# A change to a kernel

A Trainium2 kernel in Tile. Each change is traced through the code before it is run; then its result is given, and at the end why.

## The inputs

From the reference program:

~~~python
D_MODEL = 1024
BATCH = 1
SEQ = 512
DEPTH = 2
DEC_BATCH = 8
DEC_SEQ = 16
PAST_LEN = 512
CHUNK = 64
HEAD_DIM = 64
EPS = 1e-6
A_HEADS = 8
A_WIDTH = A_HEADS * HEAD_DIM
SB_BLOCK = 128
B_HEADS = 4
B_DK = 64
B_DV = 128
B_KW = B_HEADS * B_DK
B_VW = B_HEADS * B_DV
B_GATE_RANK = 16
B_GATE_TEMP = 16.0
GLA_CHUNK = 64
C_HEADS = 16
C_WIDTH = C_HEADS * HEAD_DIM
C_LEFT_CHUNKS = 8
C_WINDOW = C_LEFT_CHUNKS * CHUNK
REL_MIN = -(CHUNK - 1)
REL_MAX = 128
N_REL = REL_MAX - REL_MIN + 1
D_FF = -(-8 * D_MODEL // (3 * 256)) * 256
N_AB = (DEPTH + 1) // 2
N_C = DEPTH // 2
AB_IN = 3 * A_WIDTH + 2 * B_KW + B_VW + B_GATE_RANK + B_VW
AB_OUT = A_WIDTH + B_VW
kernel_name = "hybrid_stickbreak_gla_chunkband_stream_step"
_first_inputs = setup_inputs
_narrow_inputs = setup_inputs
~~~

The reference program's inputs, by name, type and shape:

~~~text
x_prompt: float32 [1, 512, 1024]
x_sample: float32 [8, 16, 1024]
cache_a_k: float32 [1, 8, 512, 8, 64]
cache_a_v: float32 [1, 8, 512, 8, 64]
state_b: float32 [1, 8, 4, 64, 128]
cache_c_k: float32 [1, 8, 512, 16, 64]
cache_c_v: float32 [1, 8, 512, 16, 64]
norm_mix_g: float32 [2, 1024]
norm_ffn_g: float32 [2, 1024]
w_in_ab: float32 [1, 1024, 3088]
w_gate_b: float32 [1, 16, 256]
b_gate_b: float32 [1, 256]
norm_gla_g: float32 [1, 512]
w_out_ab: float32 [1, 1024, 1024]
w_qkv_c: float32 [1, 1024, 3072]
rel_bias_c: float32 [1, 16, 192]
w_out_c: float32 [1, 1024, 1024]
w_ffn_gate: float32 [2, 1024, 2816]
w_ffn_up: float32 [2, 1024, 2816]
w_ffn_down: float32 [2, 2816, 1024]
norm_final_g: float32 [1024]
~~~

## The kernel

This version passes the check below. Parts that the changes do not touch are left out, as marked.

~~~python
from contextlib import ExitStack, contextmanager, nullcontext
import concourse.bass as bass
import concourse.tile as tile
from concourse import mybir
from concourse.masks import make_identity
from concourse._compat import with_exitstack
F32 = mybir.dt.float32
F32R = mybir.dt.float32r
BF16 = mybir.dt.bfloat16
I32 = mybir.dt.int32
AF = mybir.ActivationFunctionType
ALU = mybir.AluOpType
PSUM = bass.MemoryType.PSUM
P = 128
D = 1024
NB = 5
NT = NB * P
SEQ = 512
DB = 8
DS = 16
PAST = 512
HD = 64
AH = 8
BH = 4
CH = 16
DFF = 2816
EPS = 1e-6
NEG = -1.0e30
BIG = 3.4028234e38
N5 = 18
NKR = 4
NKT = 2
NVR = 5
NWS = 6
NW5 = 6
NQK = 4
NRAW = 2
NGT = 6
NHL = 4
TAIL = 4
ORDER = "V0 P0 G0 P1 K0 V1 M0 P2 K1 R0 M1 R2 P3 R1 R3"
MPRI = 50000
WHEN = ((20, 20, 20, 20), (4, 8, 12, 15))
BANKS = ((3, 2), (4, 1))
KTA = "bbbb"
KTC = "baba"
GROUPS = (6, 6, 6, 4)
FIRST = -1000000
LOGSET = "natural_log_exp_and_others"
# ... lines 50 to 58 left out
):
    nc = tc.nc
    const = ctx.enter_context(tc.tile_pool(name="const", bufs=1))
    pool = ctx.enter_context(tc.tile_pool(name="pool", bufs=1))
    small = ctx.enter_context(tc.tile_pool(name="small", bufs=4))
    pps = ctx.enter_context(tc.tile_pool(name="pps", bufs=3, space=PSUM))
# ... lines 65 to 67 left out
    def mixer_pools(na, nb):
        with tc.tile_pool(name="mix", bufs=1, reuse_waits="tile") as m:
            pools["stage"] = m
            with tc.tile_pool(name="pza", bufs=na, space=PSUM, reuse_waits="tile") as a:
                with tc.tile_pool(name="pzb", bufs=nb, space=PSUM, reuse_waits="tile") as b:
                    banks.update(za=a, zb=b)
                    yield
    @contextmanager
    def ffn_pools():
        with tc.tile_pool(name="ffn", bufs=1, reuse_waits="tile") as m:
            pools["stage"] = m
            with tc.tile_pool(name="pf", bufs=5, space=PSUM, reuse_waits="tile") as a:
                banks.update(za=a, zb=a)
                yield
    def tagged(tag, bufs, where="all"):
        def f(shape, name, dt=F32):
            return pools[where].tile(shape, dt, tag=tag, bufs=bufs, name=name)
        return f
    t5 = tagged("t5", N5)
    kr_ = tagged("kr", NKR, "stage")
    kt_ = tagged("kt", NKT, "stage")
    vr_ = tagged("vr", NVR, "stage")
    ws = tagged("ws", NWS)
# ... lines 91 to 97 left out
    gt_ = tagged("gt", NGT, "stage")
    u2_ = tagged("u2", 5, "stage")
    sm_ = tagged("sm", 4, "stage")
    def pp(shape, name="pp"):
        return pps.tile(shape, F32, tag="pp", name=name)
    def za(shape, name="za"):
        return banks["za"].tile(shape, F32, tag="za", name=name)
    def zb(shape, name="zb"):
        return banks["zb"].tile(shape, F32, tag="zb", name=name)
    MM = nc.tensor.matmul
    base = [0]
    @contextmanager
    def priority(p):
        old = tc.cur_priority
        if old >= 0:
            base[0] = old
        tc.cur_priority = p
        yield
        tc.cur_priority = old
    @contextmanager
    def plain():
        old = tc.cur_priority
        tc.cur_priority = base[0]
        yield
        tc.cur_priority = old
    ident = const.tile([P, P], F32, name="ident")
    make_identity(nc, ident)
    identb = const.tile([P, P], BF16, name="identb")
    nc.vector.tensor_copy(identb, ident)
    mask_a = const.tile([P, P], BF16, name="mask_a")
# ... lines 128 to 132 left out
    mean_w = const.tile([P, P], F32, name="mean_w")
    nc.gpsimd.memset(mean_w, 1.0 / 128.0)
    eps_t = const.tile([P, 1], F32, name="eps_t")
    nc.gpsimd.memset(eps_t, EPS)
    gm = const.tile([P, 4, 8], F32, name="gm")
    def load_g(i):
        src = (norm_mix_g, norm_ffn_g)[i % 2][i // 2]
        nc.sync.dma_start(gm[:, i, :], src.rearrange("(c p) -> p c", p=P))
    for i in range(1, 4):
        load_g(i)
    ggla = const.tile([P, 4], F32, name="ggla")
    nc.sync.dma_start(ggla, norm_gla_g[0].rearrange("(c p) -> p c", p=P))
    bgate = const.tile([P, 2], F32, name="bgate")
    nc.sync.dma_start(bgate, b_gate_b[0].rearrange("(c p) -> p c", p=P))
    wgate = const.tile([DS, 256], F32, name="wgate")
    nc.sync.dma_start(wgate, w_gate_b[0])
    def make_gla_masks(ch, nm):
        hi = const.tile([P, P], F32, name=f"hi{nm}")
        lo = const.tile([P, P], F32, name=f"lo{nm}")
# ... lines 152 to 166 left out
    rowm = const.tile([P, DB], F32, name="rowm")
# ... lines 168 to 177 left out
    def x_rows(src_p, src_s, b):
        return src_p[0, b * P:(b + 1) * P, :] if b < 4 else src_s
    last_exp = []
    def rstd_of(xt, sb=None):
        ss = small.tile([P, 2], F32, tag="ss", name="ss")
# ... lines 183 to 185 left out
        v = small.tile([P, 1], F32, tag="rv", name="rv")
        r = small.tile([P, 1], F32, tag="rr", name="rr")
        a = small.tile([P, 1], F32, tag="ra", name="ra")
        V = nc.vector
# ... lines 190 to 195 left out
    def norm_block(xt, gi, hT, b, sb=None, bank=None):
        r = rstd_of(xt, sb)
        for i in range(2):
            tp = (bank or za)([P, 4, P], "tp")
            h = (sb or ws)([P, 512], "h")
            (nc.vector, nc.gpsimd)[i].tensor_scalar(h, xt[i], r, -0.5, op0=ALU.mult, op1=ALU.mult)
            for j in range(4):
                nc.tensor.transpose(tp[:, j, :], h[:, j * P:(j + 1) * P], ident)
            for j in range(4):
                c = 4 * i + j
                if len(hT) == 4:
                    d = hT[c // 2][:, c % 2, b * P:(b + 1) * P]
                    if j % 2:
                        nc.vector.tensor_scalar(d, tp[:, j, :], gm[:, gi, c:c + 1], None, op0=ALU.mult)
                    else:
                        nc.scalar.activation(d, tp[:, j, :], AF.Copy, scale=gm[:, gi, c:c + 1])
                    continue
                H = hT[c][:, 0, b * P:(b + 1) * P]
                L = hT[c][:, 1, b * P:(b + 1) * P]
                g = gm[:, gi, c:c + 1]
                nc.scalar.activation(H, tp[:, j, :], AF.Copy, scale=g)
                nc.vector.scalar_tensor_tensor(
                    L, tp[:, j, :], g, H.bitcast(F32), op0=ALU.mult, op1=ALU.subtract)
    def new_hT(nm):
        return [t5([P, 2, NT], f"{nm}{c}", F32R) for c in range(8)]
    def new_fT(nm):
        return [t5([P, 2, NT], f"{nm}{c}") for c in range(4)]
    def load_raw(src, kc, n, name="raw"):
        raw = pool.tile([P, kc, n], F32, tag="raw", bufs=NRAW, name=name)
        nc.sync.dma_start(raw, src.rearrange("(k p) n -> p k n", p=P))
        return raw
    def split(rawv, kc, n):
        H = pool.tile([P, kc, n], F32R, tag="wh", bufs=NHL, name="wh")
        L = pool.tile([P, kc, n], F32R, tag="wl", bufs=NHL, name="wl")
        nc.scalar.copy(H, rawv)
        nc.vector.tensor_sub(L, rawv, H.bitcast(F32))
        return H, L
    def proj_ws(W, c0, hT, evac, n=P):
        raw = load_raw(W[:, c0:c0 + n], 8, n)
        ps = []
        HL = [split(raw[:, 4 * q:4 * q + 4, :], 4, n) for q in range(2)]
        def half(i):
            s = slice(320 * i, 320 * i + 320)
            ps.append(pp([n, 320], f"pw{i}"))
            for k in range(8):
                H, L = HL[k // 4]
                MM(ps[i], lhsT=H[:, k % 4, :], rhs=hT[k][:, 0, s], start=(k == 0), stop=False)
                MM(ps[i], lhsT=H[:, k % 4, :], rhs=hT[k][:, 1, s], start=False, stop=False)
                MM(ps[i], lhsT=L[:, k % 4, :], rhs=hT[k][:, 0, s], start=False, stop=(k == 7))
# ... lines 245 to 247 left out
    def proj_as(l, W, c0, n, lhs, evac, tail=1):
        K = len(lhs)
        ps = [pp([P, n], "pn") for _ in range(3)] + [za([P, n], "pn") for _ in range(2)]
        HL = []
        kr = 2 if n > 340 else 3
        def mms(b, k):
            bs = slice(b * P, (b + 1) * P)
            H, L = HL[k]
            MM(ps[b], lhsT=lhs[k][:, 0, bs], rhs=H, start=(k == 0), stop=False)
            MM(ps[b], lhsT=lhs[k][:, 0, bs], rhs=L, start=False, stop=False)
            MM(ps[b], lhsT=lhs[k][:, 1, bs], rhs=H, start=False, stop=(k == K - 1))
        for k0 in range(0, K, kr):
            m = min(kr, K - k0)
            raw = load_raw(W[k0 * P:(k0 + m) * P, c0:c0 + n], m, n)
            for k in range(k0, k0 + m):
                H, L = split(raw[:, k - k0:k - k0 + 1, :], 1, n)
# ... lines 264 to 271 left out
    def proj_as2(W, c0, n, hT, evac, by_block=False, early=False):
        ps = [pp([P, 2, 256], "pm") for _ in range(3)]
        HL = []
        def mms(b, q):
            bs = slice(b * P, (b + 1) * P)
            d = ps[b // 2][:, b % 2, :n]
            H, L = HL[q]
            for i in range(2):
                k = 2 * q + i
                MM(d, lhsT=hT[k][:, 0, bs], rhs=H[:, i, :],
                   start=(k == 0 and b % 2 == 0), stop=False)
                MM(d, lhsT=hT[k][:, 0, bs], rhs=L[:, i, :], start=False, stop=False)
                MM(d, lhsT=hT[k][:, 1, bs], rhs=H[:, i, :], start=False,
                   stop=(k == 7 and (b % 2 == 1 or b == NB - 1)))
        for k0 in (0, 4):
            with priority(2 * FIRST + 1000) if early else nullcontext():
                raw = load_raw(W[k0 * P:(k0 + 4) * P, c0:c0 + n], 4, n)
            for q in range(2):
                HL.append(split(raw[:, 2 * q:2 * q + 2, :], 2, n))
                if not by_block:
                    for b in range(NB):
                        mms(b, k0 // 2 + q)
# ... lines 294 to 298 left out
    def evac_q(dst, bd):
        def f(ps):
            n1 = SEQ - 320
            for s, src in ((slice(0, 320), ps[0]), (slice(320, SEQ), ps[1][:, :n1])):
                H = dst[:, 0, s]
                nc.scalar.activation(H, src, AF.Copy, scale=0.125)
                nc.vector.scalar_tensor_tensor(
                    dst[:, 1, s], src, 0.125, H.bitcast(F32), op0=ALU.mult, op1=ALU.subtract)
            sv = ps[1][:, n1:].rearrange("p (b t) -> p b t", t=DS)
            for h in range(2):
                r = slice(64 * h, 64 * h + 64)
                nc.scalar.activation(bd[r, :, h, :], sv[r], AF.Copy, scale=0.125)
        return f
    def evac_k(dst, kfd, kout_p, kout_s, hp):
        def f(ps):
            n1 = SEQ - 320
            kf = kf_([P, SEQ], "kf")
            for s, src in ((slice(0, 320), ps[0]), (slice(320, SEQ), ps[1][:, :n1])):
                nc.scalar.copy(kf[:, s], src)
            nc.scalar.copy(kfd, ps[1][:, n1:])
            nc.scalar.copy(dst[:, 0, :], kf)
            nc.vector.tensor_sub(dst[:, 1, :], kf, dst[:, 0, :].bitcast(F32))
            kn = kf_([P, NB, P], "kn")
            with priority(2 * FIRST):
# ... lines 323 to 328 left out
                nc.vector.tensor_copy(kn[:, 4, :], tp2)
            cs = slice(hp * P, (hp + 1) * P)
            nc.gpsimd.dma_start(
                kout_p.rearrange("(b p) h d -> p b (h d)", p=P)[:, :, cs], kn[:, :4, :])
# ... lines 333 to 335 left out
    def stick_break(n, z, out):
        l = ws([P, n], "l")
        nc.scalar.activation(l, z, AF.Abs)
        nc.scalar.activation(l, l, AF.Exp, scale=-1.0)
        nc.scalar.activation(l, l, AF.Ln, bias=1.0)
        nc.vector.scalar_tensor_tensor(l, z, 0.0, l, op0=ALU.max, op1=ALU.add)
        nc.vector.tensor_tensor_scan(l[:, ::-1], l[:, ::-1], l[:, ::-1], 0.0,
                                     op0=ALU.add, op1=ALU.bypass)
        out = l if out is None else out
        nc.vector.tensor_sub(out, z, l)
        nc.scalar.activation(out, out, AF.Exp)
        return out
    def softmax(n, z, out, bias):
        s = ws([P, n], "s") if out is None else out
        m = small.tile([P, 1], F32, tag="m", name="m")
        tot = small.tile([P, 1], F32, tag="tot", name="tot")
        nc.vector.tensor_tensor_reduce(out=s, in0=z, in1=bias, op0=ALU.add, op1=ALU.max,
                                       scale=1.0, scalar=-BIG, accum_out=m)
        nc.vector.tensor_scalar(m, m, -1.0, None, op0=ALU.mult)
        nc.scalar.activation(s, s, AF.Exp, bias=m, accum_out=tot)
        nc.vector.reciprocal(tot, tot)
        nc.vector.tensor_scalar(s, s, tot, None, op0=ALU.mult)
        return s
    def attend_prompt(qT, kT, v, c0, odst, weights, mask):
        for b in range(4):
            n = (b + 1) * P
            bs = slice(b * P, n)
            wTs, zs = [], []
            for h in range(2):
                z = za([P, 512], "z")
                r = slice(64 * h, 64 * h + 64)
                MM(z[:, :n], lhsT=qT[r, 0, bs], rhs=kT[r, 0, :n], start=True, stop=False)
                MM(z[:, :n], lhsT=qT[r, 0, bs], rhs=kT[r, 1, :n], start=False, stop=False)
                MM(z[:, :n], lhsT=qT[r, 1, bs], rhs=kT[r, 0, :n], start=False, stop=not mask)
                if mask:
                    MM(z[:, bs], lhsT=identb, rhs=mask_a, start=False, stop=True)
# ... lines 372 to 376 left out
                if h == 0:
                    nc.scalar.copy(wT, zv)
                else:
                    nc.vector.tensor_copy(wT, zv)
                wTs.append(wT)
                zs.append(z)
            o = zs[0][:, :P]
            for j in range(b + 1):
# ... lines 385 to 388 left out
    def new_key_scores(qbd, kfs, mask):
        zp = zb([P, DB, DS], "znp")
        for b in range(DB):
            for p in range(4):
                MM(zp[32 * p:32 * p + 32, b, :], lhsT=qbd[:, p, b].rearrange("p h t -> p (h t)"),
                   rhs=kfs[:, p, b * DS:(b + 1) * DS], start=True, stop=True, tile_position=(0, 32 * p))
        zn = znew_([P, DB, DS], "zn")
        if mask is None:
            nc.vector.tensor_copy(zn, zp)
        else:
            nc.vector.tensor_tensor(zn, zp, mask.unsqueeze(1).to_broadcast([P, DB, DS]), op=ALU.add)
        return zn
    def attend_sample(ck, cv, b, cs, qbd, zn, vnew, weights, oS, kttp):
        def rows(src):
            return src[0, b].rearrange("(j p) h d -> p j (h d)", p=P)[:, :, cs]
        vr = vp([P, 4, 512], "vr")
        with plain():
            nc.sync.dma_start(vr, rows(cv))
        z = za([P, 512], "zs")
        for j in range(4):
            kr = kr_([P, 512], "kr")
            with plain():
                nc.sync.dma_start(kr, rows(ck)[:, j, :])
            tp = (zb if kttp[j] == "b" else za)([P, 4, P], "kttp")
            for p in range(4):
                nc.tensor.transpose(tp[:, p, :], kr[:, p * P:(p + 1) * P], ident)
            kt = kt_([P, 4, P], "kt")
            if j % 2:
                nc.vector.tensor_copy(kt, tp)
            else:
                nc.scalar.copy(kt, tp)
            for p in range(4):
                MM(z[32 * p:32 * p + 32, j * P:(j + 1) * P], lhsT=qbd[:, p, b].rearrange("p h t -> p (h t)"),
                   rhs=kt[:, p, :], start=True, stop=True, tile_position=(0, 32 * p))
        zs = ws([P, 528], "zsb")
        nc.scalar.copy(zs[:, :512], z)
        nc.gpsimd.tensor_copy(zs[:, 512:], zn[:, b, :])
        w = weights(zs)
        wn = w5([P, DB, DS], "wn")
        nc.gpsimd.memset(wn, 0.0)
        nc.gpsimd.tensor_copy(wn[:, b, :], w[:, 512:528])
        wT = ws([P, 4, P], "wTs")
        wT4 = w5([P, P], "wT4")
        for j in range(4):
            nc.tensor.transpose(z[:, j * P:(j + 1) * P], w[:, j * P:(j + 1) * P], ident)
        nc.scalar.copy(wT, z.rearrange("p (j t) -> p j t", t=P))
        nc.tensor.transpose(z[:, 0:P], wn.rearrange("p b t -> p (b t)"), ident)
        nc.scalar.copy(wT4, z[:, 0:P])
        o = z[:, P:2 * P]
        for j in range(NB):
            vj = vr[:, j, :] if j < 4 else vnew
            wj = wT[:, j, :] if j < 4 else wT4
            for p in range(4):
                MM(o[32 * p:32 * p + 32, :], lhsT=wj[:, 32 * p:32 * p + 32], rhs=vj[:, p * P:(p + 1) * P],
# ... lines 443 to 447 left out
        for h in range(2):
            r = slice(64 * h, 64 * h + 64)
            nc.vector.tensor_copy(oS[r, :, b * DS:(b + 1) * DS], ot[r, :, h, :])
    oH, oL = [], []
    def load_x(src, b):
        t = qk([P, D], "x") if b < 4 else t5([P, D], "x")
        nc.sync.dma_start(t, src)
        return [t[:, :512], t[:, 512:]]
    def out_split(src, i, s):
        H = oH[i][:, :, s]
        nc.scalar.copy(H, src)
        nc.vector.tensor_sub(oL[i][:, :, s], src, H.bitcast(F32))
    def out_prompt(W, xt, gi, hT, when):
        for u in range(4):
            with priority(when[u]):
                us = slice(256 * u, 256 * u + 256)
                ps = [pp([P, 2, 256], "po") for _ in range(2)]
                HL = []
                for k0 in (0, 4):
                    raw = load_raw(W[k0 * P:(k0 + 4) * P, us], 4, 256)
                    for q in range(2):
                        HL.append(split(raw[:, 2 * q:2 * q + 2, :], 2, 256))
                for b2 in range(2):
                    for q in range(4):
                        H, L = HL[q]
                        for b in (2 * b2, 2 * b2 + 1):
                            bs = slice(b * P, (b + 1) * P)
                            d = ps[b2][:, b % 2, :]
                            for i in range(2):
                                oHc, oLc = oH[q][:, i, bs], oL[q][:, i, bs]
                                MM(d, lhsT=oHc, rhs=H[:, i, :], start=(q == 0 and i == 0 and b % 2 == 0), stop=False)
                                MM(d, lhsT=oHc, rhs=L[:, i, :], start=False, stop=False)
                                MM(d, lhsT=oLc, rhs=H[:, i, :], start=False, stop=(q == 3 and i == 1 and b % 2 == 1))
                    for b in (2 * b2, 2 * b2 + 1):
                        x = xt[b][u // 2][:, 256 * (u % 2):256 * (u % 2) + 256]
                        nc.vector.tensor_add(x, x, ps[b2][:, b % 2, :])
                        if u == 3:
                            norm_block(xt[b], gi, hT, b, kf_, pp)
    def out_sample(W, x4, gi, hT):
        ps = [za([P, 512], "ps"), zb([P, 512], "ps")]
        for u in range(2):
            for k in range(8):
                raw = kr_([P, 1, 512], "raws")
                nc.sync.dma_start(raw[:, 0, :], W[k * P:(k + 1) * P, 512 * u:512 * u + 512])
                H, L = split(raw, 1, 512)
                H, L = H[:, 0, :], L[:, 0, :]
                oHc, oLc = oH[k // 2][:, k % 2, SEQ:], oL[k // 2][:, k % 2, SEQ:]
                MM(ps[u], lhsT=oHc, rhs=H, start=(k == 0), stop=False)
                MM(ps[u], lhsT=oHc, rhs=L, start=False, stop=False)
                MM(ps[u], lhsT=oLc, rhs=H, start=False, stop=(k == 7))
            nc.vector.tensor_add(x4[u], x4[u], ps[u])
        norm_block(x4, gi, hT, 4)
    def mixer_end(W, oT, oS, xsrc, gi, hT, sample, when):
        for half in (oH, oL):
            half[:] = [t5([P, 2, NT], "oHL", F32R) for _ in range(4)]
        for i in range(4):
            out_split(oT[i], i, slice(0, SEQ))
        xt = [load_x(xsrc(b), b) for b in range(4)]
        sample()
        out_prompt(W, xt, gi, hT, when)
        xt.append(load_x(xsrc(4), 4))
        for i in range(4):
            out_split(oS[:, 2 * i:2 * i + 2, :], i, slice(SEQ, NT))
        out_sample(W, xt[4], gi, hT)
        return xt
    def operand(fT):
        n1, n2 = slice(0, 320), slice(320, NT)
        out = {}
        def block(nm, srcs):
            xs = []
            for kp in range(2):
                x = t5([P, 2, 2, 320], f"x{nm}", F32R)
                nc.scalar.copy(x[:, :, 0, :], srcs[kp])
                nc.vector.tensor_sub(x[:, :, 1, :], srcs[kp], x[:, :, 0, :].bitcast(F32))
                xs.append(x)
            out[nm] = [[xs[k // 2][:, k % 2, i, :] for k in range(4)] for i in range(2)]
        def comb(a, b):
            r = []
            for kp in range(2):
                t = ws([P, 2, 320], "xs")
                nc.vector.tensor_sub(t, a[kp], b[kp])
                r.append(t)
            return r
        b11 = [fT[kp][:, :, n1] for kp in range(2)]
        b21 = [fT[2 + kp][:, :, n1] for kp in range(2)]
        b12 = [fT[kp][:, :, n2] for kp in range(2)]
        b22 = [fT[2 + kp][:, :, n2] for kp in range(2)]
        block("b21", b21)
        block("b11", b11)
        t3 = comb(b22, b12)
        block("t3", t3)
        t1 = comb(b12, b11)
        t2 = comb(b22, t1)
        block("t2", t2)
        block("b22", b22)
        block("t1", t1)
        block("t4", comb(b21, t2))
        return out
    def fast_pair(W, c0, X, out):
        r = [pool.tile([P, 4, 256], F32, tag="raw", bufs=NRAW, name="raw"),
             pools["stage"].tile([P, 4, 256], F32, tag="rawf", bufs=2, name="raw")]
        for k in range(2):
            nc.sync.dma_start(r[k], W[512 * k:512 * k + 512, c0:c0 + 256].rearrange("(k p) n -> p k n", p=P))
        A = [[r[k][:, :, P * m:P * m + P] for k in range(2)] for m in range(2)]
        def product(ps, a, x, first=True):
            H, L = split(a, 4, P)
            for k in range(4):
                f = dict(skip_group_check=True)
                MM(ps, lhsT=H[:, k, :], rhs=X[x][0][k], start=(first and k == 0), stop=False, **f)
                MM(ps, lhsT=H[:, k, :], rhs=X[x][1][k], start=False, stop=False, **f)
                MM(ps, lhsT=L[:, k, :], rhs=X[x][0][k], start=False, stop=(k == 3), **f)
        def weights(a, b, op):
            t = sm_([P, 4, P], "sw")
            nc.gpsimd.tensor_tensor(t, a, b, op=op)
            return t
        st = {}
        def copy(ps):
            t = u2_([P, 320], "u2")
            nc.scalar.copy(t, ps)
            return t
        def head():
            st["Y"] = Y = pp([P, 320], "py")
            product(Y, A[0][1], "b21")
            st["X"] = Z = za([P, 320], "px")
            product(Z, A[0][0], "b11")
            st["P"] = copy(Z)
        def body():
            Z = st["X"]
            out(0, 0, st["Y"], st["P"])
            st["Q"] = Q = za([P, 320], "pq")
            s3 = weights(A[0][0], A[1][0], ALU.subtract)
            product(Q, s3, "t3")
            s1 = weights(A[1][0], A[1][1], ALU.add)
            s2 = weights(s1, A[0][0], ALU.subtract)
            product(Z, s2, "t2", False)
            q7 = copy(Q)
            st["U"] = copy(Z)
            Y = pp([P, 320], "py")
            s4 = weights(A[0][1], s2, ALU.subtract)
            product(Y, s4, "b22")
            product(Z, s1, "t1", False)
            out(0, 1, Z, copy(Y))
            out(1, 1, Z, q7)
        def tail():
            product(st["Q"], A[1][1], "t4", False)
            out(1, 0, st["Q"], st["U"])
        return head, body, tail
    def ffn(l, xt, fT, after):
        X = operand(fT)
        c0, silu = 0, []
        for gi, G in enumerate(GROUPS):
            gT, mats = [], []
            for c in range(c0, c0 + G, 2):
                gt = [(t5 if gi % 2 == 0 and c == c0 else gt_)([P, 2, NT], "gT", F32R) for _ in range(2)]
                gT += gt
                sg = [ws([P, 2, 320], "sg") for _ in range(2)]
                def out_g(m, n, a, b, sg=sg, done=[0, 0]):
                    nc.vector.tensor_add(sg[m][:, n, :], a, b)
                    done[m] += 1
                    if done[m] == 2:
                        with tc.issue_after(last_exp[0].ins):
                            silu.append(nc.scalar.activation(sg[m], sg[m], AF.Silu))
                def out_u(m, n, a, b, sg=sg, gt=gt, up=[None, None]):
                    if up[m] is None:
                        up[m] = ws([P, 2, 320], "up")
                    nc.vector.tensor_add(up[m][:, n, :], a, b)
                    g = gt[m].rearrange("p i (n t) -> p i n t", n=2)
                    s = sg[m][:, n, :]
                    nc.vector.tensor_mul(s, s, up[m][:, n, :])
                    nc.scalar.copy(g[:, 0, n, :], s)
                    nc.vector.tensor_sub(g[:, 1, n, :], s, g[:, 0, n, :].bitcast(F32))
                for w, o in ((w_ffn_gate, out_g), (w_ffn_up, out_u)):
                    mats.append(fast_pair(w[l], c * P, X, o))
            for i, (head, body, tail) in enumerate(mats):
                if i == 0 or not (gi == 0 and i == 1):
                    head()
                if gi == 0 and i == 0:
                    mats[1][0]()
                if i:
                    mats[i - 1][2]()
                body()
            mats[-1][2]()
            if gi == len(GROUPS) - 1:
                with tc.issue_after(silu[-1].ins):
                    nc.scalar.preload_act_table_set(LOGSET)
            for half in range(2):
                last = half == 1 and gi == len(GROUPS) - 1
                def ev(b, ps):
                    nc.vector.tensor_add(xt[b][half], xt[b][half], ps)
                    if last:
                        after(b)
                proj_as(l, w_ffn_down[l][c0 * P:(c0 + G) * P, :], 512 * half, 512, gT, ev,
                        tail=TAIL if last else 1)
            c0 += G
    stack = ExitStack()
    stack.enter_context(mixer_pools(*BANKS[0]))
    nc.scalar.preload_act_table_set(LOGSET)
    with priority(2 * FIRST):
        x0 = [load_x(x_rows(x_prompt, xs_flat, 0), 0)]
        load_g(0)
        x0.append(load_x(x_rows(x_prompt, xs_flat, 1), 1))
    with priority(2 * FIRST + 2000):
        x0 += [load_x(x_rows(x_prompt, xs_flat, b), b) for b in range(2, NB)]
    hT = new_hT("hTa")
    for b in range(NB):
        norm_block(x0[b], 0, hT, b)
    W = w_in = w_in_ab[0]
    vt4 = v4([P, D], "vt4")
    va = vp([P, 4, 512], "va")
    vb = vp([P, 4, 512], "vb")
    kfs = kfs_([P, 4, P], "kfsa")
    qbd = t5([P, 4, DB, 2, DS], "qbda")
    nc.gpsimd.memset(qbd, 0.0)
    oT = [None] * 4
    oS = t5([P, 8, P], "oSa")
    def a_pair(p):
        qT = qk([P, 2, SEQ], "qT", F32R)
        kT = qk([P, 2, SEQ], "kT", F32R)
        proj_ws(W, p * P, hT, evac_q(qT, qbd[:, p]))
        proj_ws(W, 512 + p * P, hT, evac_k(kT, kfs[:, p, :], a_k_prompt[0, 0], a_k_sample[0], p))
        return qT, kT
    def a_attend(p, qT, kT):
        if p % 2 == 0:
            oT[p // 2] = t5([P, 2, SEQ], f"oT{p // 2}")
        with priority(FIRST + 10000 * p):
            attend_prompt(qT, kT, va, p * P, oT[p // 2][:, p % 2, :],
                          lambda h, n, z: stick_break(n, z, None), True)
    def values(W, c0, vt, v4s, out_p, out_s, cs, first=False):
        for u in range(2):
            us = slice(256 * u, 256 * u + 256)
            def ev(ps):
                for i in range(2):
                    nc.vector.tensor_copy(vt[:, 2 * i:2 * i + 2, us], ps[i])
                nc.vector.tensor_copy(v4s[:, us], ps[2][:, 0, :])
            proj_as2(W, c0 + 256 * u, 256, hT, ev, by_block=first and u == 0, early=first and u == 0 and W is w_in)
        if out_p is None:
            return
        nc.gpsimd.dma_start(out_p[0, 0].rearrange("(b p) h d -> p b (h d)", p=P)[:, :, cs], vt)
        nc.gpsimd.dma_start(out_s[0].rearrange("b t h d -> (b t) (h d)")[:, cs], v4s)
    msn = const.tile([P, DS], F32, name="msn")
# ... lines 688 to 692 left out
    MM(tp, lhsT=sel.rearrange("p a t -> p (a t)"), rhs=mk, start=True, stop=True)
    nc.vector.tensor_copy(msn, tp)
    def a_sample():
        with priority(FIRST + 100000):
            zn = new_key_scores(qbd, kfs, msn)
        for b in range(DB):
            with priority(FIRST + 100000 + 1000 * (b + 1)):
                attend_sample(cache_a_k, cache_a_v, b, slice(0, 512), qbd, zn, vt4[:, :512],
                              lambda zs: stick_break(528, zs, zs), oS[:, :4, :], KTA)
    def b_gates():
        X1 = [t5([P, 2, NT], "X1") for _ in range(2)]
        glrT = t5([DS, NT], "glrT")
        def ev(ps):
            for q in range(2):
                nc.scalar.copy(glrT[:, 320 * q:320 * q + 320], ps[q])
        proj_ws(W, 2560, hT, ev, DS)
        with priority(2 * FIRST):
            for pr in range(2):
                for s in (slice(0, SEQ), slice(SEQ, NT)):
                    up = zb([P, s.stop - s.start], "up")
                    MM(up, lhsT=wgate[:, pr * P:(pr + 1) * P], rhs=glrT[:, s], start=True, stop=True)
                    nc.scalar.activation(X1[pr][:, 0, s], up, AF.Identity, bias=bgate[:, pr:pr + 1])
        return X1
    rst = const.tile([P, NT], BF16, name="rst")
# ... lines 717 to 719 left out
    def chunked(ap, n):
        return ap.rearrange("p (c t) -> p c t", t=n)
    def b_qk(pr):
        X0 = t5([P, 2, NT], "X0")
        for i, c in enumerate((1536 + pr * P, 1792 + pr * P)):
            def ev_qk(ps):
                for q in range(2):
                    nc.scalar.activation(X0[:, i, 320 * q:320 * q + 320], ps[q], AF.Copy,
                                         scale=(0.125 if i == 0 else 1.0))
            proj_ws(W, c, hT, ev_qk)
        return X0
    def b_r(hh):
        def ev_r(ps):
            e = kf_([P, NT], "er")
            for q in range(2):
                s = slice(320 * q, 320 * q + 320)
                nc.scalar.activation(e[:, s], ps[q], AF.Exp, scale=-1.0)
                nc.vector.tensor_scalar(e[:, s], e[:, s], 1.0, None, op0=ALU.add)
                nc.vector.reciprocal(e[:, s], e[:, s])
                nc.vector.tensor_mul(e[:, s], e[:, s], ps[q])
            for d, s in ((oT[2 + hh // 2][:, hh % 2, :], slice(0, SEQ)), (oS[:, 4 + hh, :], slice(SEQ, NT))):
                nc.vector.tensor_mul(d, d, e[:, s])
        proj_ws(W, 2576 + hh * P, hT, ev_r)
    def b_mix(pr, X0):
# ... lines 744 to 751 left out
        bl = small.tile([P, 16], F32, tag="bl", bufs=2, name="bl")
        ebl = small.tile([P, 16], F32, tag="ebl", bufs=2, name="ebl")
# ... lines 754 to 768 left out
        nc.vector.tensor_mul(kd, kd, kb)
        kdn = kr_([P, 4, P], "kdn")
        kdn4 = w5([P, P], "kdn4")
        tp = zb([P, 4, P], "kdtp")
# ... lines 773 to 778 left out
        S = t5([P, 9, P], "S")
        nc.gpsimd.memset(S[:, 0, :], 0.0)
        def head_v(src, h):
            return src[..., (2 * pr + h) * P:(2 * pr + h + 1) * P]
# ... lines 783 to 797 left out
        for g in range(2):
            S0.append(kt_([P, 4, P], "S0"))
            with plain():
                nc.sync.dma_start(S0[g], s0v[:, 4 * g:4 * g + 4, :])
            Sn = kr_([P, 4, P], "Sn")
            kdm = kr_([P, 4, P], "kdm")
            nc.vector.tensor_tensor(
                kdm, kdn4.unsqueeze(1).to_broadcast([P, 4, P]),
# ... lines 806 to 816 left out
        for h in range(2):
            r = slice(64 * h, 64 * h + 64)
            hh = 2 * pr + h
            ob = (kb, kd)[h]
            at = zb([P, 4, P], "at")
            for b in range(4):
                bs = slice(b * P, (b + 1) * P)
                MM(at[:, b, :], lhsT=kg[r, bs], rhs=qg[r, bs], start=True, stop=True)
            am = kr_([P, 4, P], "am")
            hi, lo = gmask_p
            nc.vector.tensor_tensor(am, at, hi.unsqueeze(1).to_broadcast([P, 4, P]), op=ALU.min)
            nc.vector.tensor_tensor(am, am, lo.unsqueeze(1).to_broadcast([P, 4, P]), op=ALU.max)
            og = zb([P, SEQ], "og")
            for b in range(4):
                MM(og[:, b * P:(b + 1) * P], lhsT=head_v(vb, h)[:, b, :], rhs=am[:, b, :],
                   start=True, stop=False)
                for c in range(2):
                    cs = slice(b * P + 64 * c, b * P + 64 * c + 64)
                    MM(og[:, cs], lhsT=S[r, 2 * b + c, :], rhs=qg[r, cs], start=False, stop=(c == 1))
            nc.scalar.copy(ob[:, :SEQ], og)
            at4 = zb([P, 2, P], "at4")
            MM(at4[:, 0, :], lhsT=kg[r, SEQ:], rhs=qg[r, SEQ:], start=True, stop=True)
# ... lines 839 to 843 left out
            for c in range(DB):
                MM(at4[:, 1, c * DS:(c + 1) * DS], lhsT=S0[c // 4][r, c % 4, :],
                   rhs=qg[r, SEQ + c * DS:SEQ + (c + 1) * DS], start=False, stop=(c == DB - 1))
            nc.scalar.copy(ob[:, SEQ:], at4[:, 1, :])
            for d, s in ((oT[2 + pr][:, h, :], slice(0, SEQ)), (oS[:, 4 + hh, :], slice(SEQ, NT))):
                n = s.stop - s.start
                sq = kr_([P, n], "sq")
                nc.scalar.activation(sq, ob[:, s], AF.Square)
                ms = zb([P, n], "ms")
                MM(ms, lhsT=mean_w, rhs=sq, start=True, stop=True)
                y = kr_([P, n], "rs")
                nc.scalar.activation(y, ms, AF.Ln, bias=eps_t)
                nc.scalar.activation(y, y, AF.Exp, scale=-0.5)
# ... lines 857 to 860 left out
                nc.vector.scalar_tensor_tensor(
                    d, ob[:, s], ggla[:, hh:hh + 1], y, op0=ALU.mult, op1=ALU.mult)
    X0 = [None, None]
    def step(t):
        k, i = t[0], int(t[1])
        if k == "P":
            a_attend(i, *a_pair(i))
        elif k == "V":
            if i == 0:
                values(W, 1024, va, vt4[:, :512], a_v_prompt, a_v_sample, slice(0, 512), True)
            else:
                values(W, 2048, vb, vt4[:, 512:], None, None, None)
        elif k == "G":
            X1s.extend(b_gates())
        elif k == "K":
            X0[i] = b_qk(i)
        elif k == "M":
            oT[2 + i] = t5([P, 2, SEQ], f"oT{2 + i}")
            with priority(FIRST + MPRI + 10000 * i):
                b_mix(i, X0[i])
        elif k == "R":
            b_r(i)
    X1s = []
    for t in ORDER.split():
        step(t)
    hT = new_fT("fT0")
    xt = mixer_end(w_out_ab[0], oT, oS, lambda b: x_rows(x_prompt, xs_flat, b), 1, hT, a_sample,
                   [FIRST + 99500 + 1000 * t for t in WHEN[0]])
    xd = tc.dram_tile([NB, P, D], F32, name="xd")
    hT2 = []
    def after0(b):
        if not hT2:
            hT2.extend(new_hT("hTc"))
        for i in range(2):
            nc.gpsimd.dma_start(xd[b][:, 512 * i:512 * i + 512], xt[b][i])
        norm_block(xt[b], 2, hT2, b)
    stack.close()
    with ffn_pools():
        ffn(0, xt, hT, after0)
    hT = hT2
    stack.enter_context(mixer_pools(*BANKS[1]))
    W = w_qkv_c[0]
    vt4 = v4([P, D], "vt4c")
    vc = [vp([P, 4, 512], "vc") for _ in range(2)]
    qbd = [t5([P, 4, DB, 2, DS], "qbdc") for _ in range(2)]
    for q in qbd:
        nc.gpsimd.memset(q, 0.0)
    kfs = [kfs_([P, 4, P], "kfsc") for _ in range(2)]
    oT = [t5([P, 2, SEQ], f"oTc{i}") for i in range(4)]
    oS = t5([P, 8, P], "oSc")
    relw = rel_ext.shape[1]
    def c_pair(p):
        qT = qk([P, 2, SEQ], "qTc", F32R)
        kT = qk([P, 2, SEQ], "kTc", F32R)
        proj_ws(W, p * P, hT, evac_q(qT, qbd[p // 4][:, p % 4]))
        proj_ws(W, D + p * P, hT, evac_k(kT, kfs[p // 4][:, p % 4, :], c_k_prompt[0, 0], c_k_sample[0], p))
        return qT, kT
    def c_attend(p, qT, kT):
        with priority(FIRST + 200000 + 10000 * p):
            bt = t5([P, 2, SEQ], "bias")
            for h in range(2):
                nc.sync.dma_start(
                    bt[:, h, :], bass.AP(tensor=rel_ext.tensor, offset=(2 * p + h) * relw,
                                         ap=[[1, P], [1, SEQ]]))
            nc.gpsimd.memset(bt[:64, :, :64], NEG)
            attend_prompt(qT, kT, vc[p // 4], (p % 4) * P, oT[p // 2][:, p % 2, :],
                          lambda h, n, z: softmax(n, z, None, bt[:, h, :n][:, ::-1]), False)
    def c_values(half):
        cs = slice(512 * half, 512 * half + 512)
        values(W, 2 * D + 512 * half, vc[half], vt4[:, cs], c_v_prompt, c_v_sample, cs, half == 0)
    def c_sample(half):
        cs = slice(512 * half, 512 * half + 512)
        p = FIRST + 300000 + 8000 * half
        with priority(p):
            bsam = vr_([P, 528], "bsam")
            for g in range(8):
                nc.sync.dma_start(
                    bsam[16 * g:16 * g + 16, :],
                    bass.AP(tensor=rel_ext.tensor, offset=(8 * half + g) * relw + 112,
                            ap=[[1, DS], [1, 528]]))
            zn = new_key_scores(qbd[half], kfs[half], None)
        for b in range(DB):
            with priority(p + 1000 * (b + 1)):
                attend_sample(cache_c_k, cache_c_v, b, cs, qbd[half], zn, vt4[:, cs],
                              lambda zs: softmax(528, zs, zs, bsam[:, ::-1]),
                              oS[:, 4 * half:4 * half + 4, :], KTC)
    for half in range(2):
        p0 = 4 * half
        if half == 0:
            c_values(half)
        pair = c_pair(p0)
        if half == 1:
            c_values(half)
        c_attend(p0, *pair)
        for p in range(p0 + 1, p0 + 4):
            c_attend(p, *c_pair(p))
    hT = new_fT("fT1")
    xt = mixer_end(w_out_c[0], oT, oS, lambda b: xd[b], 3, hT, lambda: [c_sample(h) for h in range(2)],
                   [FIRST + 299500 + 1000 * t for t in WHEN[1]])
    gf = t5([P, D], "gf")
    nc.sync.dma_start(gf, norm_final_g.unsqueeze(0).to_broadcast([P, D]))
    nc.vector.tensor_scalar(gf, gf, -0.5, None, op0=ALU.mult)
    def after1(b):
        r = rstd_of(xt[b])
        dst = y_prompt[0, b * P:(b + 1) * P, :] if b < 4 else y_sample.rearrange("b t d -> (b t) d")
        y = t5([P, D], "y")
        for i in range(2):
            s = slice(512 * i, 512 * i + 512)
            nc.vector.scalar_tensor_tensor(y[:, s], xt[b][i], r, gf[:, s], op0=ALU.mult, op1=ALU.mult)
        nc.sync.dma_start(dst, y)
    stack.close()
    with ffn_pools():
        ffn(1, xt, hT, after1)
_INS = ['x_prompt', 'x_sample', 'cache_a_k', 'cache_a_v', 'state_b', 'cache_c_k', 'cache_c_v',
        'norm_mix_g', 'norm_ffn_g', 'w_in_ab', 'w_gate_b', 'b_gate_b', 'norm_gla_g', 'w_out_ab',
        'w_qkv_c', 'rel_bias_c', 'w_out_c', 'w_ffn_gate', 'w_ffn_up', 'w_ffn_down', 'norm_final_g']
_OUTS = [
    ((1, 512, 1024), 'float32'), ((8, 16, 1024), 'float32'),
    ((1, 1, 512, 8, 64), 'float32'), ((1, 1, 512, 8, 64), 'float32'),
    ((1, 8, 16, 8, 64), 'float32'), ((1, 8, 16, 8, 64), 'float32'),
    ((1, 1, 4, 64, 128), 'float32'), ((1, 8, 4, 64, 128), 'float32'),
    ((1, 1, 512, 16, 64), 'float32'), ((1, 1, 512, 16, 64), 'float32'),
    ((1, 8, 16, 16, 64), 'float32'), ((1, 8, 16, 16, 64), 'float32'),
]
def kernel(**inputs):
    import numpy as _np
    import concourse.bacc as _bacc
    import concourse.tile as _tile
    from concourse import mybir as _mybir
    from concourse.bass_utils import run_bass_kernel_spmd as _run
    nc = _bacc.Bacc("TRN2", target_bir_lowering=False, num_devices=1)
    arrays, args = {}, []
    for name in _INS:
        a = _np.ascontiguousarray(inputs[name])
# ... lines 995 to 997 left out
        args.append(nc.dram_tensor(f"in_{name}_dram", a.shape, _mybir.dt.from_np(a.dtype), kind="ExternalInput").ap())
    for i, (shape, dtype) in enumerate(_OUTS):
        dt = _mybir.dt.from_np(_np.dtype(dtype))
        args.append(nc.dram_tensor(f"out_{i}_dram", shape, dt, kind="ExternalOutput").ap())
# ... lines 1002 to 1006 left out
~~~

## The check

Each version is built for the chip and then run in the instruction-level simulator with its race detector on. The run must end, and the outputs must be finite and agree with the reference within bounds. A version can fail by a data race, a semaphore race, a deadlock, NaN or inf, wrong values, a read of memory that it has not written, or a refusal by the build. The simulator fills memory that was never written with NaN and refuses most reads of bytes that still belong to an earlier tile. Tile gives a tile its slot at its first write; tiles of one tag take their slots in the order in which the code first writes them, while other ready work may be reordered; a deadlock over slots is found when the kernel is built.

## Change 1, to the kernel above

~~~diff
--- before.py
+++ after.py
@@ -483,72 +483,61 @@
                         nc.vector.tensor_add(x, x, ps[b2][:, b % 2, :])
                         if u == 3:
                             norm_block(xt[b], gi, hT, b, kf_, pp)
-    def out_sample(W, x4, gi, hT):
+    def out_sample(W, x4, oS):
         ps = [za([P, 512], "ps"), zb([P, 512], "ps")]
         for u in range(2):
-            for k in range(8):
-                raw = kr_([P, 1, 512], "raws")
-                nc.sync.dma_start(raw[:, 0, :], W[k * P:(k + 1) * P, 512 * u:512 * u + 512])
-                H, L = split(raw, 1, 512)
-                H, L = H[:, 0, :], L[:, 0, :]
-                oHc, oLc = oH[k // 2][:, k % 2, SEQ:], oL[k // 2][:, k % 2, SEQ:]
-                MM(ps[u], lhsT=oHc, rhs=H, start=(k == 0), stop=False)
-                MM(ps[u], lhsT=oHc, rhs=L, start=False, stop=False)
-                MM(ps[u], lhsT=oLc, rhs=H, start=False, stop=(k == 7))
+            for k in range(0, 8, 2):
+                w = t5([P, 2, 512], "wo")
+                nc.sync.dma_start(
+                    w, W[k * P:(k + 2) * P, 512 * u:512 * u + 512].rearrange("(k p) n -> p k n", p=P))
+                for i in range(2):
+                    MM(ps[u], lhsT=oS[:, k + i, :], rhs=w[:, i, :], start=(k + i == 0), stop=(k + i == 7))
             nc.vector.tensor_add(x4[u], x4[u], ps[u])
-        norm_block(x4, gi, hT, 4)
     def mixer_end(W, oT, oS, xsrc, gi, hT, sample, when):
         for half in (oH, oL):
-            half[:] = [t5([P, 2, NT], "oHL", F32R) for _ in range(4)]
+            half[:] = [t5([P, 2, SEQ], "oHL", F32R) for _ in range(4)]
         for i in range(4):
             out_split(oT[i], i, slice(0, SEQ))
         xt = [load_x(xsrc(b), b) for b in range(4)]
         sample()
         out_prompt(W, xt, gi, hT, when)
         xt.append(load_x(xsrc(4), 4))
-        for i in range(4):
-            out_split(oS[:, 2 * i:2 * i + 2, :], i, slice(SEQ, NT))
-        out_sample(W, xt[4], gi, hT)
+        out_sample(W, xt[4], oS)
         return xt
     def operand(fT):
         n1, n2 = slice(0, 320), slice(320, NT)
-        out = {}
-        def block(nm, srcs):
+        out, t = {}, {}
+        t["b11"] = [fT[kp][:, :, n1] for kp in range(2)]
+        t["b21"] = [fT[2 + kp][:, :, n1] for kp in range(2)]
+        t["b12"] = [fT[kp][:, :, n2] for kp in range(2)]
+        t["b22"] = [fT[2 + kp][:, :, n2] for kp in range(2)]
+        def comb(nm, a, b):
+            t[nm] = []
+            for kp in range(2):
+                x = ws([P, 2, 320], "xs")
+                nc.vector.tensor_sub(x, t[a][kp], t[b][kp])
+                t[nm].append(x)
+        def block(nm, where=t5):
             xs = []
             for kp in range(2):
-                x = t5([P, 2, 2, 320], f"x{nm}", F32R)
-                nc.scalar.copy(x[:, :, 0, :], srcs[kp])
-                nc.vector.tensor_sub(x[:, :, 1, :], srcs[kp], x[:, :, 0, :].bitcast(F32))
+                x = where([P, 2, 2, 320], f"x{nm}", F32R)
+                nc.scalar.copy(x[:, :, 0, :], t[nm][kp])
+                nc.vector.tensor_sub(x[:, :, 1, :], t[nm][kp], x[:, :, 0, :].bitcast(F32))
                 xs.append(x)
             out[nm] = [[xs[k // 2][:, k % 2, i, :] for k in range(4)] for i in range(2)]
-        def comb(a, b):
-            r = []
-            for kp in range(2):
-                t = ws([P, 2, 320], "xs")
-                nc.vector.tensor_sub(t, a[kp], b[kp])
-                r.append(t)
-            return r
-        b11 = [fT[kp][:, :, n1] for kp in range(2)]
-        b21 = [fT[2 + kp][:, :, n1] for kp in range(2)]
-        b12 = [fT[kp][:, :, n2] for kp in range(2)]
-        b22 = [fT[2 + kp][:, :, n2] for kp in range(2)]
-        block("b21", b21)
-        block("b11", b11)
-        t3 = comb(b22, b12)
-        block("t3", t3)
-        t1 = comb(b12, b11)
-        t2 = comb(b22, t1)
-        block("t2", t2)
-        block("b22", b22)
-        block("t1", t1)
-        block("t4", comb(b21, t2))
-        return out
+        return out, comb, block
     def fast_pair(W, c0, X, out):
         r = [pool.tile([P, 4, 256], F32, tag="raw", bufs=NRAW, name="raw"),
              pools["stage"].tile([P, 4, 256], F32, tag="rawf", bufs=2, name="raw")]
         for k in range(2):
             nc.sync.dma_start(r[k], W[512 * k:512 * k + 512, c0:c0 + 256].rearrange("(k p) n -> p k n", p=P))
         A = [[r[k][:, :, P * m:P * m + P] for k in range(2)] for m in range(2)]
+        def part(n):
+            for m in range(2):
+                ps = za([P, 320], "pb")
+                for k in range(2):
+                    product(ps, A[m][k], (("b11", "b21"), ("b12", "b22"))[n][k], k == 0)
+                out(m, n, ps, None)
         def product(ps, a, x, first=True):
             H, L = split(a, 4, P)
             for k in range(4):
@@ -591,9 +580,9 @@
         def tail():
             product(st["Q"], A[1][1], "t4", False)
             out(1, 0, st["Q"], st["U"])
-        return head, body, tail
-    def ffn(l, xt, fT, after):
-        X = operand(fT)
+        return head, body, tail, part
+    def ffn(l, xt, fT, after, last_norm):
+        X, comb, block = operand(fT)
         c0, silu = 0, []
         for gi, G in enumerate(GROUPS):
             gT, mats = [], []
@@ -602,7 +591,10 @@
                 gT += gt
                 sg = [ws([P, 2, 320], "sg") for _ in range(2)]
                 def out_g(m, n, a, b, sg=sg, done=[0, 0]):
-                    nc.vector.tensor_add(sg[m][:, n, :], a, b)
+                    if b is None:
+                        nc.scalar.copy(sg[m][:, n, :], a)
+                    else:
+                        nc.vector.tensor_add(sg[m][:, n, :], a, b)
                     done[m] += 1
                     if done[m] == 2:
                         with tc.issue_after(last_exp[0].ins):
@@ -618,12 +610,29 @@
                     nc.vector.tensor_sub(g[:, 1, n, :], s, g[:, 0, n, :].bitcast(F32))
                 for w, o in ((w_ffn_gate, out_g), (w_ffn_up, out_u)):
                     mats.append(fast_pair(w[l], c * P, X, o))
-            for i, (head, body, tail) in enumerate(mats):
-                if i == 0 or not (gi == 0 and i == 1):
+            for i, (head, body, tail, part) in enumerate(mats):
+                if gi == 0 and i == 0:
+                    block("b11")
+                    block("b21")
+                    part(0)
+                    mats[1][0]()
+                    mats[2][0]()
+                    last_norm()
+                    block("b12", gt_)
+                    block("b22")
+                    part(1)
+                    comb("t3", "b22", "b12")
+                    block("t3")
+                    comb("t1", "b12", "b11")
+                    comb("t2", "b22", "t1")
+                    block("t2")
+                    block("t1")
+                    comb("t4", "b21", "t2")
+                    block("t4")
+                    continue
+                if gi or i > 2:
                     head()
-                if gi == 0 and i == 0:
-                    mats[1][0]()
-                if i:
+                if i > (gi == 0):
                     mats[i - 1][2]()
                 body()
             mats[-1][2]()
@@ -896,7 +905,7 @@
         norm_block(xt[b], 2, hT2, b)
     stack.close()
     with ffn_pools():
-        ffn(0, xt, hT, after0)
+        ffn(0, xt, hT, after0, lambda: norm_block(xt[4], 1, hT, 4))
     hT = hT2
     stack.enter_context(mixer_pools(*BANKS[1]))
     W = w_qkv_c[0]
@@ -970,7 +979,7 @@
         nc.sync.dma_start(dst, y)
     stack.close()
     with ffn_pools():
-        ffn(1, xt, hT, after1)
+        ffn(1, xt, hT, after1, lambda: norm_block(xt[4], 3, hT, 4))
 _INS = ['x_prompt', 'x_sample', 'cache_a_k', 'cache_a_v', 'state_b', 'cache_c_k', 'cache_c_v',
         'norm_mix_g', 'norm_ffn_g', 'w_in_ab', 'w_gate_b', 'b_gate_b', 'norm_gla_g', 'w_out_ab',
         'w_qkv_c', 'rel_bias_c', 'w_out_c', 'w_ffn_gate', 'w_ffn_up', 'w_ffn_down', 'norm_final_g']
~~~

### Trace

1. The hunks in order.
- `out_sample`: `[P, 2, 512]` F32 weights from `t5`, plain fp32 matmuls with `lhsT=oS`, no `norm_block`. PSUM `za`, `zb`.
- `mixer_end`: `oHL` shrinks to `SEQ`; the split of `oS` goes.
- `operand`: returns lazy `comb` and `block(nm, where)`; tags `ws`, `t5`, `gt`.
- `fast_pair`: new `part(n)`, a `za` tile `[P, 320]` per m.
- `out_g`: ScalarE copy when `b is None`.
- `ffn` loop: a new order for gi = 0, i = 0, with two early heads and `last_norm()`.
- The `ffn` calls: `norm_block(xt[4], ...)` now runs inside `ffn_pools`.

2. `out_sample` operands. `oS` is `[P, 8, P]` F32, so `oS[:, k + i, :]` is 128×128; `w[:, i, :]` is 128×512, one bank. k + i runs 0..7, with start at 0 and stop at 7. A `wo` tile is 4096 B per partition, under the 5120 B of `[P, 2, NT]`, and is freed by its own two matmuls. `oHL` is read only below column 512, which fits the smaller shape.

3. Who writes `fT` before the first read? `b11` and `b21` cover columns 0..319, written by `norm_block` for b = 0..2 in `out_prompt`. `b12` and `b22` cover 320..639, and 512..639 come from `last_norm()`, which precedes `block("b12", gt_)`. `X["b12"]` is looked up inside `product`, at `part(1)`, after that block. The arithmetic holds: out(m, n) = A[m][0]·B1n + A[m][1]·B2n, accumulated in one bank with `first` at k == 0.

4. Loop conditions for gi = 0, with mats 0..5. i = 1: no head, no tail, body 1. i = 2: tail 1, body 2. i = 3: head 3, tail 2, body 3. Each of mats 1..5 gets head, body and tail once, and mat 0 uses `part` only.

5. Raw weights. Tag `rawf` has `bufs=2` and `raw` has `NRAW = 2`. Mats 0, 1, 2 each load one of each, in that order, so mat 2's load needs a slot held by mat 0 or mat 1. Mat 0's raw is last read in `part(1)`, and mat 1's in tail 1. The code now writes `mats[2][0]()` before `part(1)`. Does the order of first writes close a cycle?

6. Tags `wh`/`wl` (`NHL = 4`) are first written by `split` in code order:
- part(0): pairs 1–4
- head 1: pairs 5, 6
- head 2: pairs 7, 8
- part(1): pairs 9–12

Pair 7 is `split(A[0][1])` of mat 2, and reads mat 2's `r[1]`, a `rawf` tile. That DMA needs a free `rawf` slot. Mat 0's `r[1]` is released only after pairs 10 and 12, which are `product(ps, A[m][1], "b22", False)` in `part(1)`. Mat 1's `r[1]` is released only after tail 1, later still. Pair 10 may be first written only after pair 7, since tiles of one tag are first written in code order. The chain is: pair 7 waits for the `rawf` slot, the slot waits for pairs 10 and 12, and pair 10 waits for pair 7.

7. The same test on tag `raw`. Pair 8 reads mat 2's `r[0]`, which needs mat 0's `r[0]` free. That tile is read by pairs 9 and 11. This is a second cycle of the same form. The `za` tag points the same way: head 2's `px` is first written before the `pb` tiles of `part(1)`, and its matmuls need pair 8.

8. How did the old order avoid this? It ran head 0, head 1, body 0, then for i = 1 tail 0 and body 1, and head 2 only at i = 2. Tail 0 made the last read of mat 0's raw before head 2's split, so two mats were live against two slots. The new order needs three mats live: mat 0 until `part(1)`, mat 1 until its tail, and mat 2 from its head. Three tiles against two slots cannot be met by reordering other ready work, because both releasing reads pass through `wh` and `wl` tiles that follow pair 7.

9. Remaining places, PSUM. `pf` has 5 banks. part(0) takes two `pb` tiles, freed by `nc.scalar.copy(sg[m][:, n, :], a)`. The heads hold two `px`. `last_norm` takes two `tp`, and part(1) two `pb`, each short-lived, so three free banks suffice. `pp` holds Y of mats 1 and 2, which is 2 of 3 slots; body 1 frees its Y through `out(0, 0, ...)` before taking another. The count itself is not exceeded.

10. Tag `gt` (`NGT = 6`). Group 0 takes its c = 0 pair from `t5` and four `gT` tiles from `gt_`. `block("b12", gt_)` adds two `[P, 2, 2, 320]` tiles of 5120 B, the same size as `gT`. That makes 6 of 6, and the b12 tiles are freed after part(1). The tag does not grow.

11. Tag `ws` (6). At `last_norm` only the two `sg` tiles of c = 0 are written; the two `h` tiles bring it to 4. The `comb` tiles follow: t3 (2, freed by its block), then t1 and t2 (4) beside `sg` (2), making 6. t4 needs 2 more, freed when `block("t1")` finishes with t1, which is earlier in code order. That is tight but closes.

12. `tc.issue_after(last_exp[0].ins)`: `last_exp` is presumably filled in `rstd_of`, whose lines are left out, so this is not judged. Both Silu calls of mat 0 come in part(1), after `last_norm`, when `done[m]` reaches 2. The tails of `proj_as` are also left out and take no part in the cycle.

13. Weighing. Data flow, shapes and operands of the new code close in steps 2–4, and the slot counts in steps 9–11. The fault in steps 5–8 is certain on every schedule: head 2 is written ahead of `part(1)`, while `raw` and `rawf` have two slots each and mat 0's tiles are still needed by splits that follow head 2's in the `wh`/`wl` order. It lies in layer 0's first group. A deadlock over slots is found when the kernel is built, so it should be met before any simulation. The forecast is a slot deadlock reported at build.

Verdict before the run: it deadlocks (chance of passing: 4 in 100).

### Result

The version deadlocked.

~~~text
DeadlockException: Deadlock detected!
Tile raw_4835 (needed by I-4837, InstDMACopy from kernel.py::533) is waiting for a slot of tag 'rawf' of pool 'ffn' (bufs=2); all of that tag's slots are held by raw_4823, raw_4827.
Tile raw_4838 (needed by I-4840, InstDMACopy from kernel.py::533) is waiting for a slot of tag 'raw' (without tag= or offset=, a tile's tag is its name) of pool 'pool' (bufs=2); all of that tag's slots are held by raw_4822, raw_4834.
Tile sw_5279 (needed by I-5280, InstTensorTensor from kernel.py::550) is waiting for a slot of tag 'sm' of pool 'ffn' (bufs=4); all of that tag's slots are held by sw_5169, sw_5187, sw_5189, sw_5212.
If the tiles on a line above must be live at the same time, raise bufs= for their tag or give some of them another tag.
  line 1011, in kernel: with _tile.TileContext(nc, schedule_with_timeline_sim=True) as tc:
~~~

## Trying a fix

Step 6 found it: raw_4835, likely mat 2's second half, waits for `rawf` (bufs=2), held by raw_4823 and raw_4827 of mats 0 and 1. The `raw` and `sm` lines follow from it. With head 2 still ahead of `part(1)`, a third slot is needed; `gt` lends one without more space.

~~~diff
--- before.py
+++ after.py
@@ -527,6 +527,7 @@
             out[nm] = [[xs[k // 2][:, k % 2, i, :] for k in range(4)] for i in range(2)]
         return out, comb, block
-    def fast_pair(W, c0, X, out):
+    def fast_pair(W, c0, X, out, early=False):
         r = [pool.tile([P, 4, 256], F32, tag="raw", bufs=NRAW, name="raw"),
+             gt_([P, 4, 256], "raw") if early else
              pools["stage"].tile([P, 4, 256], F32, tag="rawf", bufs=2, name="raw")]
         for k in range(2):
@@ -610,5 +611,5 @@
                     nc.vector.tensor_sub(g[:, 1, n, :], s, g[:, 0, n, :].bitcast(F32))
                 for w, o in ((w_ffn_gate, out_g), (w_ffn_up, out_u)):
-                    mats.append(fast_pair(w[l], c * P, X, o))
+                    mats.append(fast_pair(w[l], c * P, X, o, gi == 0 and len(mats) == 2))
             for i, (head, body, tail, part) in enumerate(mats):
                 if gi == 0 and i == 0:
~~~

Mat 2's second half takes 4096 of a 5120-byte `gt` slot, so head 2 can run. In `gt` it and the two `b12` tiles make three of six, and all leave before the four `gT` tiles are needed. Mat 1's first `raw` tile leaves once its weight sums are formed, so two `raw` slots suffice. A hidden fault in `ws`, `t5` at 18 of 18 in layer 1, or left-out lines remains the risk. Chance of passing: 80 in 100.

The patched version passed the check.

The patched version passed in the simulator, not on a chip. This confirms that lending mat 2's second half a `gt` slot cures the fault with head 2 still early; it gives up one spare `gt` slot for a while. One forecast phrase is incomplete: "once its weight sums are formed" leaves out `product(Z, A[0][0], "b11")` in head 1, which also reads mat 1's first `raw` tile.

## Why change 1 failed

The deciding rule comes from the check's description: tiles of one tag are first written in code order. Where the releasing reads of all of a tag's slots need `wh`/`wl` tiles behind the waiting stage's own, none of those slots can therefore come free.

The original kernel was protected by its order: tail 0 ran before head 2, so at most two mats needed `rawf` tiles at once.

On a chip. The build stops while the instructions are being ordered, so no program exists and nothing reaches a chip.

The trace in hindsight. Step 6 decided it with the `rawf` cycle.

Step 5 is false in "mat 1's in tail 1": that holds for `r[1]` only. Its `r[0]` is last read by `weights(s1, A[0][0], ...)` in body 1, which needs no `wh` tile.

Step 7 is false in "needs mat 0's `r[0]` free" and "a second cycle": raw_4834, likely mat 2's, already holds a `raw` slot, freed by mat 1. Step 8's "both releasing reads pass through `wh` and `wl`" and step 13's blame on `raw` hold for `rawf` alone. The patched version bears this out: it leaves `raw` at two slots and builds.

Step 12 rested on a guess about left-out `rstd_of`. The patched version keeps that line and passes.

To carry over. When a stage is hoisted ahead of another in a Tile kernel, count the live tiles of each tag it loads. Then check, tile by tile, whether a read that must end before the slot is freed writes, or waits for, a tile of a tag whose code order now puts it behind the hoisted stage.
